# A change to a kernel

A Trainium2 kernel in raw Bass. Each change is traced through the code before it is run; then its result is given, and at the end why.

## The inputs

From the reference program:

~~~python
D_MODEL = 1024
BATCH = 1
SEQ = 512
DEPTH = 1
DEC_BATCH = 1
DEC_SEQ = 1024
PAST_LEN = 128
HEAD_DIM = 64
HQ_A = 8
HKV_A = 2
H_B = 8
D_MIX = (HQ_A + H_B) * HEAD_DIM
SPLITS = (HQ_A * HEAD_DIM,
          HQ_A * HEAD_DIM + HKV_A * HEAD_DIM,
          HQ_A * HEAD_DIM + 2 * HKV_A * HEAD_DIM,
          HQ_A * HEAD_DIM + 2 * HKV_A * HEAD_DIM + H_B * HEAD_DIM,
          HQ_A * HEAD_DIM + 2 * HKV_A * HEAD_DIM + 2 * H_B * HEAD_DIM)
D_IN = HQ_A * HEAD_DIM + 2 * HKV_A * HEAD_DIM + 3 * H_B * HEAD_DIM
WINDOW = 128
BLK = 128
ROPE_THETA = 500000.0
ROT_DIM = HEAD_DIM // 4
GRID_W = 64
NA_ROWS = 8
NA_COLS = 16
NA_QROWS = 2
N_COLBLK = GRID_W // NA_COLS
KEY_COLS = 2 * NA_COLS
N_EXPERTS = 16
CAP_FACTOR = 2
D_EXPERT = 2 * D_MODEL
RMS_EPS = 1e-6
NEG_INF = -1e30
kernel_name = "hymba_window_natten_ec_moe_encoder"
_drawn_inputs = setup_inputs
def setup_inputs(seed: int = 0) -> dict:
    key = jax.random.key(seed)
    ks = jax.random.split(key, 16)
    f32 = jnp.float32
    nrm = lambda k, shape, s: jax.random.normal(k, shape, f32) * s
    return {
        "x_prompt": nrm(ks[0], (BATCH, SEQ, D_MODEL), 1.0),
        "x_sample": nrm(ks[1], (DEC_BATCH, DEC_SEQ, D_MODEL), 1.0),
        "g_attn": 1.0 + nrm(ks[2], (DEPTH, D_MODEL), 0.01),
        "w_in": nrm(ks[3], (DEPTH, D_MODEL, D_IN), D_MODEL ** -0.5),
        "g_out_a": 1.0 + nrm(ks[4], (DEPTH, HQ_A * HEAD_DIM), 0.01),
        "g_out_b": 1.0 + nrm(ks[5], (DEPTH, H_B * HEAD_DIM), 0.01),
        "sink_a": nrm(ks[6], (DEPTH, HQ_A), 0.5),
        "rpb_b": nrm(ks[7], (DEPTH, H_B, 2 * NA_ROWS - 1, 2 * NA_COLS - 1), 0.1),
        "w_out": nrm(ks[8], (DEPTH, D_MIX, D_MODEL), D_MIX ** -0.5),
        "g_ffn": 1.0 + nrm(ks[9], (DEPTH, D_MODEL), 0.01),
        "w_router": nrm(ks[10], (DEPTH, D_MODEL, N_EXPERTS), D_MODEL ** -0.5),
        "w_gate": nrm(ks[11], (DEPTH, N_EXPERTS, D_MODEL, D_EXPERT), D_MODEL ** -0.5),
        "w_up": nrm(ks[12], (DEPTH, N_EXPERTS, D_MODEL, D_EXPERT), D_MODEL ** -0.5),
        "w_down": nrm(ks[13], (DEPTH, N_EXPERTS, D_EXPERT, D_MODEL), D_EXPERT ** -0.5),
        "g_final": 1.0 + nrm(ks[14], (D_MODEL,), 0.01),
    }
def setup_inputs(seed=0):
    import zlib
    import numpy as np
    out = dict(_drawn_inputs(seed))
    spreads = {}
    factors = {'g_attn': 3.62,
     'g_out_a': 7.271,
     'g_out_b': 17.638,
     'sink_a': 64.0,
     'g_ffn': 6.211,
     'g_final': 32.886}
    for name, (base, spread) in spreads.items():
        noise = np.random.default_rng([zlib.crc32(name.encode()), seed]).standard_normal(out[name].shape)
        drawn = base * np.exp(spread * noise) if base else spread * noise
        out[name] = __import__('jax').numpy.asarray(drawn.astype(out[name].dtype))
    for name, factor in factors.items():
        out[name] = (out[name] * factor).astype(out[name].dtype)
    return out
~~~

## The kernel

This version passes the check below. Parts that the changes do not touch are left out, as marked.

~~~python
import numpy as np
from contextlib import ExitStack
import concourse.bass as bass
from concourse import mybir
F32 = mybir.dt.float32
F32R = mybir.dt.float32r
BF16 = mybir.dt.bfloat16
U32 = mybir.dt.uint32
ACT = mybir.ActivationFunctionType
ALU = mybir.AluOpType
AX = mybir.AxisListType
P = 128
D = 1024
DT = D // P
S_TOK, P_TOK = 1024, 512
TOK = S_TOK + P_TOK
TILES = TOK // P
S_TILES = S_TOK // P
GROUP = 512
G_TILES = GROUP // P
GROUPS = TOK // GROUP
HD = 64
# ... lines 23 to 33 stand in the diff
NEG = -1e30
EXPERTS = 16
DF = 2048
FT = DF // P
S_CAP, P_CAP = 2 * S_TOK // EXPERTS, 2 * P_TOK // EXPERTS
CAP = S_CAP + P_CAP
SEGMENTS = 4
SEG_AT = 32
SEG_ROWS = SEG_AT * (SEGMENTS - 1) + EXPERTS
PROMPT_AT = 2 * SEG_AT
S_SEG, P_SEG = S_TOK // 2, P_TOK // 2
class Tokens:
    def __init__(self, sample, prompt):
        self.sample, self.prompt = sample, prompt
    def at(self, rows, chunk, first, n):
        if first < S_TOK:
            return self.sample[rows, chunk, first:first + n]
        return self.prompt[rows, chunk, first - S_TOK:first - S_TOK + n]
class Values:
    def __init__(self, sample, prompt):
        self.sample, self.prompt = sample, prompt
    def tiles(self, first, n):
        if first < S_TILES:
# ... lines 57 to 65 stand in the diff
def buffers(nc, ctx):
    def sb(name, shape, dt=F32):
        return ctx.enter_context(nc.sbuf_tensor(name, shape, dt))
    def ps(name, shape, dt=F32):
        return ctx.enter_context(nc.psum_tensor(name, shape, dt))
    def sem(name):
        return ctx.enter_context(nc.semaphore(name))
    return sb, ps, sem
def three_pass(nc, out, stationary, moving, first, last):
    (sh, sl), (mh, ml) = stationary, moving
    nc.tensor.matmul(out, sh, mh, start=first, stop=False)
    nc.tensor.matmul(out, sh, ml, start=False, stop=False)
    return nc.tensor.matmul(out, sl, mh, start=False, stop=last)
# ... lines 79 to 94 left out
def project(nc, d, keep):
    ctx = ExitStack()
    with ctx:
        sb, ps, sem = buffers(nc, ctx)
        X_SLOTS, W_SLOTS, AHEAD = 2, 3, 2
        x = sb("pj_x", [P, X_SLOTS, D])
# ... lines 101 to 108 left out
        ident = sb("pj_ident", [P, P])
        x0_hi = sb("pj_x0_hi", [P, DT, GROUP], F32R)
        x0_lo = sb("pj_x0_lo", [P, DT, GROUP], F32R)
        x_hi, x_lo = [x0_hi, keep.x1_hi, x0_hi], [x0_lo, keep.x1_lo, x0_lo]
        w = sb("pj_w", [P, W_SLOTS, D])
        w_hi = sb("pj_w_hi", [P, W_SLOTS, DT, P], F32R)
        w_lo = sb("pj_w_lo", [P, W_SLOTS, DT, P], F32R)
        cos = sb("pj_cos", [P, GROUP])
# ... lines 117 to 125 stand in the diff
        w_in = [sem(f"pj_w_in{i}") for i in range(W_SLOTS)]
        table_in = sem("pj_table_in")
# ... lines 128 to 130 left out
        normed = sem("pj_normed")
        transposed = sem("pj_transposed")
        hi_x = sem("pj_hi_x")
        lo_x = sem("pj_lo_x")
        hi_w = sem("pj_hi_w")
        lo_w = sem("pj_lo_w")
        chunk_done = sem("pj_chunk_done")
        taken = sem("pj_taken")
        shuffled = sem("pj_shuffled")
        rotated = sem("pj_rotated")
# ... lines 141 to 148 stand in the diff
                return (g + 1) * G_TILES + FIRST_PREP.index(n - after)
            return None
        @block.sync
        def _(sp):
            def load_x(t):
                if t >= X_SLOTS:
                    sp.wait_ge(normed, t - X_SLOTS + 1)
                sp.dma_start(x[:, t % X_SLOTS, :], d["x"][t // G_TILES, t % G_TILES]).then_inc(x_in[t % X_SLOTS], 16)
            def load_w(i):
                if i >= W_SLOTS:
                    sp.wait_ge(lo_w, i - W_SLOTS + 1)
                sp.dma_start(w[:, i % W_SLOTS, :], d["w_in"][i % CHUNKS]).then_inc(w_in[i % W_SLOTS], 16)
            def load_tables(g):
                if g:
# ... lines 163 to 168 stand in the diff
            load_x(1)
            load_w(0)
# ... lines 171 to 175 left out
            for i in range(N):
                g, n = divmod(i, CHUNKS)
                if i + W_SLOTS < N:
                    load_w(i + W_SLOTS)
                if next_tile(i, -1) is not None:
# ... lines 181 to 186 stand in the diff
        @block.scalar
        def _(act):
            def split(i):
                act.wait_ge(w_in[i % W_SLOTS], 16 * (i // W_SLOTS + 1))
                if i >= W_SLOTS:
                    act.wait_ge(chunk_done, i - W_SLOTS + 1)
                act.activation(w_hi[:, i % W_SLOTS, :, :].rearrange("p j c -> p (j c)"),
                               w[:, i % W_SLOTS, :], ACT.Copy).then_inc(hi_w, 1)
# ... lines 195 to 203 left out
            def high(t):
                g, c = t // G_TILES, t % G_TILES * P
                for h in range(2):
                    act.wait_ge(transposed, 2 * t + h + 1)
                    act.activation(x_hi[g][:, 4 * h:4 * h + 4, c:c + P],
                                   turn_ps[2 * (t % 2) + h][:].rearrange("p (j c) -> p j c", j=4),
                                   ACT.Copy).then_inc(hi_x, 1)
# ... lines 211 to 217 left out
            measure(3)
            for t in range(1, G_TILES):
# ... lines 220 to 247 stand in the diff
                    measure(next_tile(i, 0))
                if next_tile(i, 3) is not None:
                    high(next_tile(i, 3))
        @block.vector
        def _(dve):
# ... lines 253 to 282 left out
            for t in range(1, G_TILES):
                low(t)
            for i in range(N + 2):
                if i + AHEAD < N:
                    split(i + AHEAD)
                g, q = divmod(i - 1, CHUNKS)
# ... lines 289 to 295 stand in the diff
                    dve.wait_ge(shuffled, r + 1)
                    dve.tensor_tensor(turned[:], turned[:], sin[:], ALU.mult).then_inc(rotated, 1)
                    dve.tensor_tensor(mine, mine, cos[:], ALU.mult).then_inc(rotated, 1)
                    dve.wait_ge(rotated, 2 * r + 2)
                    dst = (keep.q.at(slice(0, P), q, g * GROUP, GROUP) if q < QA
                           else keep.k.at(slice(0, P), 0, g * GROUP, GROUP))
# ... lines 302 to 308 stand in the diff
                    norm(next_tile(i, 1))
                if next_tile(i, 3) is not None:
                    low(next_tile(i, 3))
        @block.tensor
        def _(pe):
            def turn(t):
                pe.wait_ge(normed, t + 1)
                for h in range(2):
                    if t >= 2:
                        pe.wait_ge(lo_x, 2 * (t - 2) + h + 1)
                    for j in range(4):
                        c0 = (4 * h + j) * P
                        last = nc.tensor.transpose(turn_ps[2 * (t % 2) + h][:, j * P:(j + 1) * P],
                                                   xn[:, c0:c0 + P], ident[:])
                    last.then_inc(transposed, 1)
            pe.wait_ge(const_in, 32)
            for t in range(G_TILES):
                turn(t)
            for i in range(N + 1):
# ... lines 328 to 347 stand in the diff
                    last.then_inc(v_turned, 1)
# ... lines 349 to 354 stand in the diff
BIAS_STRIPS = [0, 1, 3]
NEAR_KEYS = 12 * K_COLS
V_ROWS = P // K_COLS
NEAR_ROWS = [(0, 0, 12), (8, 4, 12), (0, 0, 8)]
GRID_H = [16, 16, 8]
V_TILES = [(0, V_ROWS * i) for i in range(4)] + [(S_TOK, V_ROWS * i) for i in range(2)]
class Window:
    def __init__(self, tile, first_key, keys, mask_at):
        self.window = True
        self.tile, self.first_key, self.keys, self.mask_at = tile, first_key, keys, mask_at
class Near:
    def __init__(self, number, kind, strip):
        self.window = False
        self.number, self.kind, self.strip = number, kind, strip
        self.group = 0 if kind < 2 else S_TOK
        self.q_row, self.k_row, rows = NEAR_ROWS[kind]
        self.keys = rows * K_COLS
        self.v_tiles = [V_TILES.index((self.group, self.k_row + V_ROWS * i)) for i in range(self.keys // P)]
def attention_blocks():
    window = []
    for first, tiles in ((0, S_TILES), (S_TILES, TILES - S_TILES)):
        for b in range(tiles):
            lo, hi = max(b - 1, 0), min(b + 1, tiles - 1)
            window.append(Window(first + b, first + lo, (hi - lo + 1) * P, (lo - b + 1) * P))
    near = [Near(3 * strip + kind, kind, strip) for strip in range(STRIPS) for kind in range(3)]
# ... lines 380 to 382 left out
def attend(nc, d, keep):
    ctx = ExitStack()
    with ctx:
        sb, ps, sem = buffers(nc, ctx)
        blocks = attention_blocks()
        units = [(b, pair, bi) for bi, b in enumerate(blocks) for pair in range(PAIRS)]
# ... lines 389 to 408 stand in the diff
            sb(f"at_{n}", [P, STATS, 2]) for n in ("top", "neg_top", "at_sink", "e_sink", "sums", "den", "rden"))
        score = [ps(f"at_score{i}", [P, 512]) for i in range(SCORES)]
# ... lines 411 to 417 stand in the diff
        scored = sem("at_scored")
        added = sem("at_added")
# ... lines 420 to 422 left out
        sink_exped = sem("at_sink_exped")
        summed = sem("at_summed")
# ... lines 425 to 433 stand in the diff
        scaled = sem("at_scaled")
        stored = [sem(f"at_stored{i}") for i in range(2)]
        block = ctx.enter_context(nc.Block())
        @block.sync
        def _(sp):
            def load_bias(n):
                b = blocks[near_start[n] // PAIRS]
# ... lines 441 to 451 stand in the diff
                    sp.dma_start(d["o"][b.tile][:, 0:512], o[:, bi % 2, :]).then_inc(stored[bi % 2], 16)
                else:
                    rows = d["o_grid"][(b.group // GRID_W) + b.q_row:(b.group // GRID_W) + b.q_row + Q_ROWS,
                                       b.strip * Q_COLS:(b.strip + 1) * Q_COLS, 512:1024]
# ... lines 456 to 483 stand in the diff
                if u >= 3:
                    v = u - 3
                    act.wait_ge(weighed, v + 1)
                    if v >= 2:
                        act.wait_ge(o_turned, v - 1)
                    act.activation(o_turn[:, v % 2, :], mixed_ps[:, 0:P], ACT.Copy).then_inc(o_copied, 1)
                if 1 <= u < N + 1:
                    v = u - 1
                    keys = units[v][0].keys
                    act.wait_ge(flipped_ps, 2 * v + 1)
                    if 2 * v >= FLIPS:
                        act.wait_ge(weighed, v - FLIPS // 2 + 1)
                    act.activation(flipped[:, 2 * v % FLIPS, 0:keys], flip_ps[0][:, 0:keys],
                                   ACT.Copy).then_inc(copied[0], 1)
                if u < N:
                    b, r = units[u][0], u % STATS
                    act.wait_ge(bounded, u + 1)
                    for h in range(2):
                        p = probs[:, (2 * u + h) % PROBS, 0:b.keys]
                        act.activation(p, p, ACT.Exp, bias=neg_top[:, r, h:h + 1],
                                       accum_out=sums[:, r, h:h + 1]).then_inc(exped, 1)
# ... lines 505 to 515 stand in the diff
            dve.tensor_scalar(neg_sink[:], sink[:], -1.0, None, ALU.mult).then_inc(negated, 1)
            dve.wait_ge(negated, 1)
            for u in range(N + 3):
                if u < N:
                    b, pair, bi = units[u]
                    r = u % STATS
                    if not b.window and pair == 0:
                        dve.wait_ge(bias_in[b.number % BIASES], 16 * (b.number // BIASES + 1))
                    for h in range(2):
                        dve.wait_ge(scored, 2 * u + h + 1)
                        if 2 * u + h >= PROBS:
                            dve.wait_ge(flipped_ps, 2 * (u - PROBS // 2 + 1))
# ... lines 528 to 546 left out
                if 1 <= u < N + 1:
# ... lines 548 to 559 left out
                    if 2 * v >= FLIPS:
                        dve.wait_ge(weighed, v - FLIPS // 2 + 1)
                    dve.tensor_copy(flipped[:, (2 * v + 1) % FLIPS, 0:keys],
                                    flip_ps[1][:, 0:keys]).then_inc(copied[1], 1)
                if u >= 3:
# ... lines 565 to 570 left out
                    if b.window:
                        dst = o[:, bi % 2, :].rearrange("p (h c e) -> p h c e", h=2, c=PAIRS)[:, :, pair, :]
                    else:
                        dst = o[:, bi % 2, pair * P:(pair + 1) * P].rearrange("p (h e) -> p h e", h=2)
# ... lines 575 to 579 left out
        def _(pe):
            pe.wait_ge(const_in, 48)
            for u in range(N + 3):
                if u < N:
                    b, pair, bi = units[u]
                    for h in range(2):
                        if 2 * u + h >= SCORES:
                            pe.wait_ge(added, 2 * u + h - SCORES + 1)
                        rows = slice(h * HD, (h + 1) * HD)
# ... lines 589 to 596 left out
                        nc.tensor.matmul(score[(2 * u + h) % SCORES][:, 0:b.keys], q, k, start=True, stop=True).then_inc(scored, 1)
                if 1 <= u < N + 1:
                    v = u - 1
                    for h in range(2):
# ... lines 601 to 603 left out
                        for c in range(0, units[v][0].keys, P):
                            last = nc.tensor.transpose(flip_ps[h][:, c:c + P],
                                                       probs[:, (2 * v + h) % PROBS, c:c + P], ident[:])
                        last.then_inc(flipped_ps, 1)
                if u >= 3:
# ... lines 609 to 612 left out
                    nc.tensor.transpose(out_ps[:, 0:P], o_turn[:, v % 2, :],
                                        ident[:]).then_inc(o_turned, 1)
                if 2 <= u < N + 2:
# ... lines 616 to 622 stand in the diff
                        pe.wait_ge(copied[h], v + 1)
                    tiles = b.keys // P
                    for i in range(tiles):
                        for h in range(2):
                            if b.window:
                                values = keep.v.tiles(b.first_key + i, 1)[:, 0, h * HD:(h + 1) * HD]
                            else:
                                slot = (len(V_TILES) * b.strip + b.v_tiles[i]) % V_SLOTS
                                values = v_near[:, slot, pair * P + h * HD:pair * P + (h + 1) * HD]
                            last = nc.tensor.matmul(mixed_ps[h * HD:(h + 1) * HD, 0:P], values,
# ... lines 633 to 647 stand in the diff
    found, placed, dropped = steps
    first, width = (PROMPT_AT, P_SEG) if prompt else (0, S_SEG)
    part, c = slice(first, first + SEG_AT + EXPERTS), slice(8 * r, 8 * r + 8)
    rows, other = (route.rows[part, i, 0:width] for i in (r % 2, 1 - r % 2))
    if done:
        dve.wait_ge(dropped, done)
    dve.max(route.best[part, c], rows).then_inc(found, 1)
    dve.wait_ge(found, done + 1)
    dve.max_index(route.at[part, c], route.best[part, c], rows).then_inc(placed, 1)
    dve.match_replace(other, route.best[part, c], rows, -2.0).then_inc(dropped, 1)
ROUTER_COLS = 32
ROUTER_PARTS = P // ROUTER_COLS
LOGITS = slice(P, P + EXPERTS)
def mix(nc, d, route):
    ctx = ExitStack()
    with ctx:
        sb, ps, sem = buffers(nc, ctx)
        HALF = D // 2
        w = sb("mx_w", [P, DT, D])
        w_hi = sb("mx_w_hi", [P, DT, D], F32R)
        w_lo = sb("mx_w_lo", [P, DT, D], F32R)
# ... lines 669 to 673 left out
        ident = sb("mx_ident", [P, P])
# ... lines 675 to 692 left out
        w_in = [sem(f"mx_w_in{i}") for i in range(DT)]
# ... lines 694 to 713 left out
        block = ctx.enter_context(nc.Block())
        @block.sync
        def _(sp):
            def load(t):
                sp.wait_ge(normed1, 2 * (t - 1))
                sp.dma_start(o[:, t % 2, :], d["o"][t]).then_inc(o_in[t % 2], 16)
                sp.wait_ge(summed, 2 * (t - 1))
                sp.dma_start(x[:, t % 2, :], d["x_tiles"][t]).then_inc(x_in[t % 2], 16)
            sp.dma_start(o[:, 0, :], d["o"][0]).then_inc(o_in[0], 16)
            sp.dma_start(gain_out[:], d["g_out"]).then_inc(const_in, 16)
            sp.dma_start(ident[:], d["ident"]).then_inc(const_in, 16)
            for j in range(DT):
                sp.dma_start(w[:, j, :], d["w_out"][j]).then_inc(w_in[j], 16)
                if j == 3:
                    sp.dma_start(o[:, 1, :], d["o"][1]).then_inc(o_in[1], 16)
            for t in range(2):
                sp.dma_start(x[:, t, :], d["x_tiles"][t]).then_inc(x_in[t], 16)
            sp.dma_start(gain_ffn[:], d["g_ffn"]).then_inc(late_in, 16)
            sp.dma_start(w_router[:], d["w_router"]).then_inc(late_in, 16)
            sp.dma_start(gather_parts[:], d["gather_parts"]).then_inc(late_in, 16)
            for t in range(TILES):
                if t + 2 < TILES:
                    load(t + 2)
                sp.wait_ge(summed, 2 * (t + 1))
                sp.dma_start(d["acc_tiles"][t], x2[:, t % 2, :]).then_inc(x2_out[t % 2], 16)
                sp.wait_ge(normed2, t + 1)
                sp.dma_start(d["h_tiles"][t], h[:, t % 2, :]).then_inc(h_out[t % 2], 16)
            for i in range(2):
                sp.wait_ge(x2_out[i], 16 * TILES // 2)
                sp.wait_ge(h_out[i], 16 * TILES // 2)
        @block.gpsimd
        def _(pool):
            pool.memset(eps[:], EPS).then_inc(ready, 1)
            pool.memset(route.rows[:, 0, :], 0.0).then_inc(ready, 1)
            pool.memset(route.best[:], 0.0).then_inc(ready, 1)
            pool.memset(route.lists[:], 0.0).then_inc(ready, 1)
        @block.scalar
        def _(act):
            squares = 0
            def square(src, dst):
                nonlocal squares
                act.wait_ge(squared, squares)
                act.activation(junk[:, 0:src.shape[-1]], src, ACT.Square, accum_out=dst).then_inc(squared, 1)
                squares += 1
            act.wait_ge(ready, 2)
            for s in range(-1, TILES + 2):
# ... lines 760 to 777 left out
                if 0 <= t < TILES:
                    for k in range(2):
# ... lines 780 to 782 left out
                        act.activation(ht[:, 4 * k:4 * k + 4, :].rearrange("p j c -> p (j c)"),
                                       bank[6 + k][:], ACT.Copy).then_inc(ht_copied, 1)
                    act.wait_ge(parted, t + 1)
                    act.activation(parts[:], bank[6][:, 0:P], ACT.Copy).then_inc(parts_copied, 1)
                t = s + 1
                if t < TILES:
                    for k in range(2):
# ... lines 790 to 792 left out
                        act.activation(m_hi[:, t % 2, 4 * k:4 * k + 4, :].rearrange("p j c -> p (j c)"),
                                       bank[k][:], ACT.Copy).then_inc(hi_m, 1)
                    if t == 0:
                        for j in range(DT):
                            act.wait_ge(w_in[j], 16)
                            act.activation(w_hi[:, j, :], w[:, j, :], ACT.Copy).then_inc(hi_w, 1)
                t = s - 2
                if 0 <= t < TILES:
# ... lines 801 to 803 left out
                    act.activation(route.rows[row:row + EXPERTS, 0, col:col + P], bank[7][0:EXPERTS, 0:P],
                                   ACT.Copy).then_inc(rowed, 1)
# ... lines 806 to 958 left out
    def __init__(self, sem, sorted_sb, mine, span, bank):
        self.steps = [sem(f"ch_{n}") for n in ("found", "placed", "dropped")]
        self.listed, self.turned, self.taken = sem("ch_listed"), sem("ch_turned"), sem("ch_taken")
        self.compared, self.moved, self.done = sem("ch_compared"), sem("ch_moved"), sem("ch_done")
        self.turned_sb, self.mine, self.span, self.bank = sorted_sb, mine, span, bank
# ... lines 964 to 967 left out
        first = (PROMPT_AT if prompt else 0) + SEG_AT * h
        part = slice(first, first + EXPERTS)
        best, at = route.best[part, 0:cap], route.at[part, 0:cap]
# ... lines 971 to 1007 left out
        last = nc.tensor.transpose(ch.bank[:, i * SEG_ROWS:(i + 1) * SEG_ROWS], route.lists[:, i, :],
                                   ident[0:SEG_ROWS, 0:SEG_ROWS])
    last.then_inc(ch.turned, 1)
WIDE = 512
HALVES = D // WIDE
ROWS4 = 4
W_COLS = ROWS4 * WIDE
# ... lines 1015 to 1018 left out
def experts(nc, d, route):
    ctx = ExitStack()
    with ctx:
        sb, ps, sem = buffers(nc, ctx)
        SLOTS, AHEAD = 4, 3
        w = sb("ex_w", [P, SLOTS, W_COLS])
        w_hi = sb("ex_w_hi", [P, SLOTS, W_COLS], F32R)
        w_lo = sb("ex_w_lo", [P, SLOTS, W_COLS], F32R)
        ident = sb("ex_ident", [P, P])
# ... lines 1028 to 1055 left out
        w_in = [sem(f"ex_w_in{i}") for i in range(SLOTS)]
        hi_w = sem("ex_hi_w")
        lo_w = sem("ex_lo_w")
        chunk_done = sem("ex_chunk_done")
# ... lines 1060 to 1067 left out
        columns = sem("ex_columns")
# ... lines 1069 to 1073 left out
        block = ctx.enter_context(nc.Block())
# ... lines 1075 to 1077 left out
        def _(sp):
            sp.dma_start(ident[:], d["ident"]).then_inc(const_in, 16)
            with sp.Fori(0, EXPERTS) as e:
                for c in range(W_CHUNKS):
                    sp.wait_ge(lo_w, e * W_CHUNKS + c + 1)
                    if c == SLOTS:
                        sp.wait_ge(gathered, (e + 1) * 32)
                    sp.dma_start(w[:, c % SLOTS, :], d["w_experts"][e, c]).then_inc(w_in[c % SLOTS], 16)
            for c in range(AHEAD):
                sp.wait_ge(lo_w, EXPERTS * W_CHUNKS + c + 1)
                sp.dma_start(w[:, c % SLOTS, :], d["w_experts"][0, c]).then_inc(w_in[c % SLOTS], 16)
# ... lines 1089 to 1183 left out
        def _(dve):
# ... lines 1185 to 1188 left out
            def low_x(fills, i):
                src, hi, lo = x_parts(i)
                dve.wait_ge(hi_x, fills + i + 1)
                dve.tensor_tensor(lo, src, hi.bitcast(F32), ALU.subtract).then_inc(lo_x, 1)
# ... lines 1193 to 1198 left out
            with dve.Fori(0, EXPERTS) as e:
                spans, halves = e * SPANS, e * HALVES
                for c in range(W_CHUNKS + 1):
# ... lines 1202 to 1213 left out
                    if c in DOWN_STEP:
# ... lines 1215 to 1219 left out
                        if k == 0:
                            dve.wait_ge(columns, FIRST_COPIES + (e + 1) * COPIES)
# ... lines 1222 to 1236 left out
        def _(pe):
            def turn_x(i):
# ... lines 1239 to 1245 left out
                last.then_inc(x_turned, 1)
            pe.wait_ge(const_in, 16)
            pe.sem_inc(chunk_done, START)
# ... lines 1249 to 1256 left out
            with pe.Fori(0, EXPERTS) as e:
                spans, halves = e * SPANS, e * HALVES
                def multiply_up(c, out):
# ... lines 1260 to 1267 left out
                    last.then_inc(chunk_done, 1)
                def multiply_down(c, out, first_row):
                    slot = c % SLOTS
                    for r in range(ROWS4):
# ... lines 1272 to 1279 left out
                        last = nc.tensor.matmul(out[1], both, lo, start=False, stop=stop)
                    last.then_inc(chunk_done, 1)
                pe.wait_ge(lo_x, (e + 1) * FILLS)
                for c in range(W_CHUNKS):
                    pe.wait_ge(lo_w, e * W_CHUNKS + c + 1 + SLOTS)
                    if c < UP_CHUNKS:
                        n, kind = divmod(c, 2)
# ... lines 1287 to 1309 left out
def finish(nc, d):
    ctx = ExitStack()
    with ctx:
        sb, ps, sem = buffers(nc, ctx)
# ... lines 1314 to 1323 left out
        block = ctx.enter_context(nc.Block())
        @block.sync
        def _(sp):
            sp.dma_start(x[:, 0, :], d["acc_tiles"][0]).then_inc(x_in[0], 16)
            sp.dma_start(gain[:], d["g_final"]).then_inc(const_in, 16)
            for t in range(1, TILES):
                sp.dma_start(x[:, t, :], d["acc_tiles"][t]).then_inc(x_in[t], 16)
            for t in range(TILES):
                sp.wait_ge(normed, t + 1)
                sp.dma_start(d["out_tiles"][t], x[:, t, :]).then_inc(stored, 16)
            sp.wait_ge(stored, 16 * TILES)
        @block.gpsimd
        def _(pool):
            pool.memset(eps[:], EPS).then_inc(eps_set, 1)
        @block.scalar
        def _(act):
            act.wait_ge(eps_set, 1)
            for t in range(TILES):
                act.wait_ge(x_in[t], 16)
                act.wait_ge(squared, t)
                act.activation(junk[:], x[:, t, :], ACT.Square, accum_out=ss[:, t:t + 1]).then_inc(squared, 1)
                act.wait_ge(squared, t + 1)
                act.activation(rt[:, t:t + 1], ss[:, t:t + 1], ACT.Sqrt, bias=eps[:],
                               scale=1.0 / D).then_inc(root, 1)
        @block.vector
        def _(dve):
            dve.wait_ge(const_in, 16)
            for t in range(TILES):
                dve.wait_ge(root, t + 1)
                inverse_root(dve, refined, t * REFINE, ss[:, t:t + 1], rt[:, t:t + 1],
                             [tmp[:, i:i + 1] for i in range(3)], rs[:, t:t + 1], 1.0 / D)
                dve.scalar_tensor_tensor(out=x[:, t, :], in0=x[:, t, :], scalar=rs[:, t:t + 1],
                                         in1=gain[:], op0=ALU.mult, op1=ALU.mult).then_inc(normed, 1)
# ... lines 1357 to 1362 stand in the diff
    d["h_tiles"] = d["h"].rearrange("(t p) e -> t p e", p=P)
    d["acc_tiles"] = d["acc"].rearrange("(t p) e -> t p e", p=P)
    d["out_tiles"] = d["out"].rearrange("(t p) e -> t p e", p=P)
# ... lines 1366 to 1379 stand in the diff
        sb, _, _ = buffers(nc, outer)
        route = Route(
            rows=sb("rows", [SEG_ROWS, 2, S_SEG]),
            best=sb("best", [SEG_ROWS, S_CAP]),
            at=sb("best_at", [SEG_ROWS, S_CAP], U32),
# ... lines 1385 to 1391 left out
def columns():
    qa0, ka0, va0 = 0, 512, 640
# ... lines 1394 to 1403 stand in the diff
    return q0 + q // Q_COLS, Q_COLS * strip + q % Q_COLS, k0 + k // K_COLS, KEY_COL[strip] + k % K_COLS
def constants():
    c = {}
    inv = np.float32(500000.0) ** (-(np.arange(ROT_HALF, dtype=np.float32) * np.float32(2.0))
                                   / np.float32(2 * ROT_HALF))
    ang = (np.arange(S_TOK, dtype=np.float32)[:, None] * inv[None, :]).astype(np.float32)
# ... lines 1410 to 1418 left out
    i, j = np.arange(P)[:, None], np.arange(3 * P)[None, :]
    c["band"] = np.where(np.abs(j - P - i) <= P, 0.0, NEG).astype(np.float32)
    c["ident"] = np.eye(P, dtype=np.float32)
    c["gather_parts"] = np.tile(np.eye(ROUTER_COLS, EXPERTS, dtype=np.float32), (ROUTER_PARTS, 1))
    return c
def layouts(i):
# ... lines 1425 to 1432 stand in the diff
        for strip in BIAS_STRIPS:
            qr, qc, kr, kc = near_positions(kind, strip)
            rs, cs = np.clip(qr - 4, 0, GRID_H[kind] - KEY_ROWS), np.clip(qc - 8, 0, GRID_W - 16)
            seen = (kr >= rs) & (kr < rs + KEY_ROWS) & (kc >= cs) & (kc < cs + 16)
            ridx = np.where(seen, kr - qr + KEY_ROWS - 1, 2 * KEY_ROWS - 1)
# ... lines 1438 to 1455 left out
def kernel(**inputs):
# ... lines 1457 to 1462 left out
    for name, value in arrays.items():
        value = np.ascontiguousarray(value)
        feeds[f"in_{name}"] = value
        d[name] = nc.dram_tensor(f"in_{name}", value.shape, mybir.dt.from_np(value.dtype),
                                 kind="ExternalInput").ap()
# ... lines 1468 to 1471 left out
~~~

## The check

Each version is built for the chip and then run in the instruction-level simulator with its race detector on. The run must end, and the outputs must be finite and agree with the reference within bounds. A version can fail by a data race, a semaphore race, a deadlock, NaN or inf, wrong values, a read of memory that it has not written, or a refusal by the build. The simulator fills memory that was never written with NaN and refuses most reads of bytes that still belong to an earlier tile. The race detector takes semaphore waits and drains, with what follows from them, as order. Queue order serves between TensorE's matmuls and transposes, except in the row-tile case below; on another engine it does not order a compute instruction's write after an earlier compute instruction's read, whatever the distance. It also counts as data races, when nothing orders them, two engines on one PSUM bank and 32-partition quadrant, reads included; two matmuls from different row tiles of one tiling mode into one bank and quadrant; and two Pool instructions in which different Q7 cores both read or both write the same 16 partitions, the cores being counted from each operand's start partition. A wait on an engine's compute instruction covers its earlier compute instructions. Most reads of SBUF or PSUM bytes last written under another tensor's name are refused, padding included.

## Change 1, to the kernel above

~~~diff
--- before.py
+++ after.py
@@ -23,11 +23,14 @@
 ROT_HALF = 8
 GRID_W = 64
 KEY_ROWS = 8
-QA, KA, QB, KB = 4, 1, 4, 4
-V_CHUNKS = 5
+QA, KA, VA, QB, KB = 4, 1, 1, 4, 4
 ROTATED = QA + KA
-CHUNKS = QA + KA + QB + KB + V_CHUNKS
-FIRST_V = CHUNKS - V_CHUNKS
+FIRST_QB = ROTATED + VA
+FIRST_KB = FIRST_QB + QB
+TURNED = FIRST_KB + KB
+VB = 4
+CHUNKS = TURNED + VB
+NEAR_WIDTH = 512
 TURN = [p + ROT_HALF if p < ROT_HALF else p - ROT_HALF if p < 2 * ROT_HALF else p for p in range(32)]
 EPS = 1e-6
 SCALE = float(HD) ** -0.5
@@ -57,9 +60,10 @@
             return self.sample[:, first:first + n, :]
         return self.prompt[:, first - S_TILES:first - S_TILES + n, :]
 class Heads:
-    def __init__(self, q, k, v, vt, x1_hi, x1_lo):
-        self.q, self.k, self.v, self.vt = q, k, v, vt
+    def __init__(self, q, k, v, flipped, x1_hi, x1_lo, near_stored):
+        self.q, self.k, self.v, self.flipped = q, k, v, flipped
         self.x1_hi, self.x1_lo = x1_hi, x1_lo
+        self.near_stored = near_stored
 class Route:
     def __init__(self, rows, best, at, lists, gates, index):
         self.rows, self.best, self.at, self.lists, self.gates, self.index = rows, best, at, lists, gates, index
@@ -117,9 +121,11 @@
         sin = sb("pj_sin", [P, GROUP])
         raw = sb("pj_raw", [P, 2, GROUP])
         turned = sb("pj_turned", [P, GROUP])
+        near = sb("pj_near", [P, G_TILES, NEAR_WIDTH])
         turn_ps = [ps(f"pj_turn{i}", [P, 512]) for i in range(4)]
         out_ps = [ps(f"pj_out{i}", [P, 512]) for i in range(2)]
         v_ps = ps("pj_v", [P, 512])
+        near_ps = [v_ps, ps("pj_near_ps", [P, 512])] + out_ps
         const_in = sem("pj_const_in")
         eps_set = sem("pj_eps_set")
         x_in = [sem(f"pj_x_in{i}") for i in range(X_SLOTS)]
@@ -141,8 +147,14 @@
         again_done = sem("pj_again_done")
         v_turned = sem("pj_v_turned")
         v_copied = sem("pj_v_copied")
+        near_done = sem("pj_near_done")
+        near_taken = sem("pj_near_taken")
         block = ctx.enter_context(nc.Block())
         N = GROUPS * CHUNKS
+        def taken_with(i):
+            g, n = divmod(i, CHUNKS)
+            return g * TURNED + n + 1
+        LAST_ORDER = [2, 3, 0, 1]
         def next_tile(i, after):
             g, n = divmod(i, CHUNKS)
             if g + 1 < GROUPS and n - after in FIRST_PREP:
@@ -163,6 +175,10 @@
                     sp.wait_ge(again_done, g * ROTATED)
                 sp.dma_start(cos[:], d["cos"][g]).then_inc(table_in, 16)
                 sp.dma_start(sin[:], d["sin"][g]).then_inc(table_in, 16)
+            def store_near(g):
+                for k, t in enumerate(LAST_ORDER):
+                    sp.wait_ge(near_taken, g * G_TILES + k + 1)
+                    sp.dma_start(d["v"][g * G_TILES + t], near[:, t, :]).then_inc(keep.near_stored, 16)
             load_x(0)
             sp.dma_start(gain[:], d["g_attn"]).then_inc(const_in, 16)
             sp.dma_start(ident[:], d["ident"]).then_inc(const_in, 16)
@@ -181,6 +197,9 @@
                     load_x(next_tile(i, -1))
                 if n == ROTATED + 3 and g + 1 < GROUPS:
                     load_tables(g + 1)
+                if n == 3 and g:
+                    store_near(g - 1)
+            store_near(GROUPS - 1)
         @block.gpsimd
         def _(pool):
             pool.memset(eps[:], EPS).then_inc(eps_set, 1)
@@ -220,28 +239,32 @@
                 high(t)
             for i in range(N + 1):
                 if 0 < i:
-                    act.wait_ge(chunk_done, i)
                     g, q = divmod(i - 1, CHUNKS)
+                    if q < CHUNKS - 1:
+                        act.wait_ge(chunk_done, i)
                     src, t0 = out_ps[(i - 1) % 2][:], g * GROUP
-                    if q < ROTATED or q == FIRST_V:
-                        slot = (q if q < ROTATED else ROTATED) % 2
-                        if q < ROTATED and g * ROTATED + q >= 2:
+                    if q <= ROTATED:
+                        if g * ROTATED + q >= 2:
                             act.wait_ge(again_done, g * ROTATED + q - 1)
-                        elif q == FIRST_V:
-                            act.wait_ge(again_done, (g + 1) * ROTATED)
-                        act.activation(raw[:, slot, :], src, ACT.Copy,
+                        act.activation(raw[:, q % 2, :], src, ACT.Copy,
                                        scale=SCALE if q < QA else 1.0).then_inc(taken, 1)
-                    elif q < ROTATED + QB:
-                        dst = keep.q.at(slice(0, P), QA + q - ROTATED, t0, GROUP)
+                    elif q < FIRST_KB:
+                        dst = keep.q.at(slice(0, P), QA + q - FIRST_QB, t0, GROUP)
                         act.activation(dst.rearrange("p (s r c) -> p r s c", s=STRIPS, r=Q_ROWS),
                                        src.rearrange("p (r s c) -> p r s c", s=STRIPS, r=Q_ROWS),
                                        ACT.Copy, scale=SCALE).then_inc(taken, 1)
-                    elif q < FIRST_V:
-                        act.activation(keep.k.at(slice(0, P), KA + q - ROTATED - QB, t0, GROUP), src,
+                    elif q < TURNED:
+                        act.activation(keep.k.at(slice(0, P), KA + q - FIRST_KB, t0, GROUP), src,
                                        ACT.Copy).then_inc(taken, 1)
-                    else:
-                        act.activation(keep.vt.at(slice(0, P), q - FIRST_V - 1, t0, GROUP), src,
-                                       ACT.Copy).then_inc(taken, 1)
+                    elif q == CHUNKS - 1:
+                        if g:
+                            act.wait_ge(keep.near_stored, 16 * G_TILES * g)
+                        for k, t in enumerate(LAST_ORDER):
+                            if k < G_TILES - 1:
+                                act.wait_ge(near_done, g * (G_TILES - 1) + k + 1)
+                            else:
+                                act.wait_ge(chunk_done, i)
+                            act.activation(near[:, t, :], near_ps[t][:], ACT.Copy).then_inc(near_taken, 1)
                 if i + AHEAD < N:
                     split(i + AHEAD)
                 if next_tile(i, 0) is not None:
@@ -289,7 +312,7 @@
                 if i > 0 and q < ROTATED and g < GROUPS:
                     r = g * ROTATED + q
                     mine = raw[:, q % 2, :]
-                    dve.wait_ge(taken, i)
+                    dve.wait_ge(taken, taken_with(i - 1))
                     dve.stream_shuffle(turned[:], mine, TURN).then_inc(shuffled, 1)
                     if q == 0:
                         dve.wait_ge(table_in, g * 32 + 32)
@@ -302,7 +325,7 @@
                     dve.tensor_tensor(dst, mine, turned[:], ALU.add).then_inc(again_done, 1)
                     dve.wait_ge(again_done, r + 1)
                 g, q = divmod(i - 2, CHUNKS)
-                if q == FIRST_V and g < GROUPS:
+                if q == ROTATED and g < GROUPS:
                     dve.wait_ge(v_turned, g + 1)
                     dve.tensor_copy(keep.v.tiles(g * G_TILES, G_TILES), v_ps[:].rearrange("p (t c) -> p t c", t=G_TILES)).then_inc(v_copied, 1)
                 if next_tile(i, 1) is not None:
@@ -328,20 +351,41 @@
                 g, n = divmod(i, CHUNKS)
                 if i < N:
                     pe.wait_ge(lo_w, i + 1)
-                    if i >= 2:
-                        pe.wait_ge(taken, i - 1)
                     if n == 0:
                         pe.wait_ge(lo_x, (g + 1) * (2 * G_TILES))
                     s = i % W_SLOTS
-                    for j in range(DT):
-                        last = three_pass(nc, out_ps[i % 2][:], (w_hi[:, s, j, :], w_lo[:, s, j, :]),
-                                          (x_hi[g][:, j, :], x_lo[g][:, j, :]), j == 0, j == DT - 1)
+                    if n < TURNED:
+                        if n >= 2:
+                            pe.wait_ge(taken, taken_with(i - 2))
+                        elif g:
+                            pe.wait_ge(near_taken, (g - 1) * G_TILES + n + 1)
+                        for j in range(DT):
+                            last = three_pass(nc, out_ps[i % 2][:], (w_hi[:, s, j, :], w_lo[:, s, j, :]),
+                                              (x_hi[g][:, j, :], x_lo[g][:, j, :]), j == 0, j == DT - 1)
+                    else:
+                        m = n - TURNED
+                        if m == 0:
+                            pe.wait_ge(v_copied, g + 1)
+                            if g:
+                                pe.wait_ge(near_taken, g * G_TILES)
+                        for t in LAST_ORDER if m == VB - 1 else range(G_TILES):
+                            if m == 0 and t >= 2:
+                                pe.wait_ge(taken, taken_with(g * CHUNKS + TURNED - 4 + t))
+                            c = slice(t * P, (t + 1) * P)
+                            for j in range(2):
+                                k = 2 * m + j
+                                hi, lo = (x[:, s, 4 * j:4 * j + 4, :].rearrange("p j c -> p (j c)") for x in (w_hi, w_lo))
+                                last = three_pass(nc, near_ps[t][:], (x_hi[g][:, k, c], x_lo[g][:, k, c]), (hi, lo),
+                                                  k == 0, k == DT - 1)
+                            if m == VB - 1 and t != LAST_ORDER[-1]:
+                                last.then_inc(near_done, 1)
                     last.then_inc(chunk_done, 1)
                 g, q = divmod(i - 1, CHUNKS)
-                if q == FIRST_V:
-                    pe.wait_ge(taken, i)
+                if q == ROTATED:
+                    pe.wait_ge(taken, taken_with(i - 1))
                     if g:
                         pe.wait_ge(v_copied, g)
+                        pe.wait_ge(near_taken, g * G_TILES)
                     for t in range(G_TILES):
                         c = slice(t * P, (t + 1) * P)
                         last = nc.tensor.transpose(v_ps[:, c], raw[:, ROTATED % 2, c], ident[:])
@@ -349,6 +393,7 @@
                 if next_tile(i, 2) is not None:
                     turn(next_tile(i, 2))
 WINDOW_KEYS = 3 * P
+FLIPS = 6
 PAIRS = 4
 STRIPS, Q_ROWS, Q_COLS, K_COLS = 4, 8, 16, 32
 KEY_COL = [0, 8, 24, 32]
@@ -389,20 +434,15 @@
         N = len(units)
         window_units = [sum(x[0].window for x in units[:u]) for u in range(N)]
         near_start = {b.number: PAIRS * bi for bi, b in enumerate(blocks) if not b.window}
-        PROBS, STATS, FLIPS, BIASES, V_SLOTS, SCORES = 6, 4, 6, 3, 2 * len(V_TILES), 3
-        v_step = {}
-        for n in range(STRIPS * len(V_TILES)):
-            strip, i = divmod(n, len(V_TILES))
-            v_step[near_start[3 * (strip - 1) + i // 2] + 1 + 2 * (i % 2) if strip else n] = n
+        PROBS, STATS, BIASES, V_SLOTS, SCORES = 6, 4, 3, 2 * len(V_TILES), 3
         bias = sb("at_bias", [P, BIASES, 2 * PAIRS, NEAR_KEYS])
         band = sb("at_band", [P, WINDOW_KEYS])
         sink = sb("at_sink", [P, 2 * PAIRS])
         neg_sink = sb("at_neg_sink", [P, 2 * PAIRS])
         ident = sb("at_ident", [P, P])
-        v_stage = sb("at_v_stage", [P, 2, PAIRS, P])
         v_near = sb("at_v_near", [P, V_SLOTS, PAIRS * P])
         probs = sb("at_probs", [P, PROBS, NEAR_KEYS])
-        flipped = sb("at_flipped", [P, FLIPS, NEAR_KEYS])
+        flipped = keep.flipped
         o = sb("at_o", [P, 2, 512])
         o_turn = sb("at_o_turn", [P, 2, P])
         top, neg_top, at_sink, e_sink, sums, den, rden = (
@@ -411,7 +451,6 @@
         flip_ps = [ps(f"at_flip{h}", [P, 512]) for h in range(2)]
         mixed_ps = ps("at_mixed", [P, 512])
         out_ps = ps("at_out", [P, 512])
-        v_ps = ps("at_v", [P, 512])
         const_in = sem("at_const_in")
         bias_in = [sem(f"at_bias_in{i}") for i in range(BIASES)]
         negated = sem("at_negated")
@@ -425,9 +464,7 @@
         inverted = sem("at_inverted")
         flipped_ps = sem("at_flipped_ps")
         copied = [sem("at_copied_act"), sem("at_copied_dve")]
-        v_staged = sem("at_v_staged")
-        v_turned = sem("at_v_turned")
-        v_copied = sem("at_v_copied")
+        v_in = [sem(f"at_v_in{i}") for i in range(2)]
         weighed = sem("at_weighed")
         o_copied = sem("at_o_copied")
         o_turned = sem("at_o_turned")
@@ -441,11 +478,19 @@
                 slot, strip = n % BIASES, BIAS_STRIPS.index(1 if b.strip == 2 else b.strip)
                 sp.dma_start(bias[:, slot, :, 0:b.keys],
                              d["near_bias"][b.kind, strip][:, :, 0:b.keys]).then_inc(bias_in[slot], 16)
+            def load_values(strip):
+                for i, (group, row) in enumerate(V_TILES):
+                    first = group // GRID_W + row
+                    rows = d["v_grid"][first:first + V_ROWS, KEY_COL[strip]:KEY_COL[strip] + K_COLS, :]
+                    sp.dma_start(v_near[:, (len(V_TILES) * strip + i) % V_SLOTS, :], rows).then_inc(v_in[strip % 2], 16)
             sp.dma_start(ident[:], d["ident"]).then_inc(const_in, 16)
             sp.dma_start(band[:], d["band"]).then_inc(const_in, 16)
             sp.dma_start(sink[:], d["sink"]).then_inc(const_in, 16)
             for n in range(BIASES):
                 load_bias(n)
+            sp.wait_ge(keep.near_stored, 16 * TILES)
+            load_values(0)
+            load_values(1)
             for bi, b in enumerate(blocks):
                 sp.wait_ge(scaled, PAIRS * (bi + 1))
                 if b.window:
@@ -456,28 +501,10 @@
                     sp.dma_start(rows, o[:, bi % 2, :]).then_inc(stored[bi % 2], 16)
                     if b.number + BIASES < len(near_start):
                         load_bias(b.number + BIASES)
+                    if b.kind == 2 and b.strip + 2 < STRIPS:
+                        load_values(b.strip + 2)
             for i in range(2):
                 sp.wait_ge(stored[i], 16 * len(blocks) // 2)
-        @block.gpsimd
-        def _(pool):
-            def stage_v(n):
-                strip, i = divmod(n, len(V_TILES))
-                t0 = V_TILES[i][0] + V_TILES[i][1] * GRID_W
-                if n >= 2:
-                    pool.wait_ge(v_turned, n - 1)
-                for c in range(PAIRS):
-                    src = keep.vt.at(slice(0, P), c, t0, V_ROWS * GRID_W).rearrange("p (r c) -> p r c", c=GRID_W)
-                    pool.tensor_copy(v_stage[:, n % 2, c, :].rearrange("p (r c) -> p r c", c=K_COLS),
-                                     src[:, :, KEY_COL[strip]:KEY_COL[strip] + K_COLS]).then_inc(v_staged, 1)
-            step_of = {n: u for u, n in v_step.items()}
-            for u in range(N):
-                for n in step_of:
-                    if u == (step_of[n - 2] + 1 if n >= 2 else 0):
-                        stage_v(n)
-        def v_slots_free(eng, n):
-            if n >= V_SLOTS:
-                last_block = 3 * (n // len(V_TILES) - 1) - 1
-                eng.wait_ge(weighed, near_start[last_block] + PAIRS)
         @block.scalar
         def _(act):
             for u in range(N + 3):
@@ -505,11 +532,6 @@
                     if b.window:
                         act.wait_ge(sink_at, window_units[u] + 1)
                         act.activation(e_sink[:, r, :], at_sink[:, r, :], ACT.Exp).then_inc(sink_exped, 1)
-                if u in v_step:
-                    n = v_step[u]
-                    act.wait_ge(v_turned, n + 1)
-                    v_slots_free(act, n)
-                    act.activation(v_near[:, n % V_SLOTS, :], v_ps[:], ACT.Copy).then_inc(v_copied, 1)
         @block.vector
         def _(dve):
             dve.wait_ge(const_in, 48)
@@ -616,7 +638,7 @@
                     v = u - 2
                     b, pair, bi = units[v]
                     if not b.window and pair == 0:
-                        pe.wait_ge(v_copied, len(V_TILES) * (b.strip + 1))
+                        pe.wait_ge(v_in[b.strip % 2], 16 * len(V_TILES) * (b.strip // 2 + 1))
                     if v >= 1:
                         pe.wait_ge(o_copied, v)
                     for h in range(2):
@@ -633,15 +655,6 @@
                                                     flipped[:, (2 * v + h) % FLIPS, i * P:(i + 1) * P],
                                                     start=i == 0, stop=i == tiles - 1, tile_position=(0, h * HD))
                     last.then_inc(weighed, 1)
-                if u in v_step:
-                    n = v_step[u]
-                    if n >= 1:
-                        pe.wait_ge(v_copied, n)
-                    pe.wait_ge(v_staged, PAIRS * (n + 1))
-                    for c in range(PAIRS):
-                        last = nc.tensor.transpose(v_ps[:, c * P:(c + 1) * P], v_stage[:, n % 2, c, :],
-                                                   ident[:])
-                    last.then_inc(v_turned, 1)
 S_ROUNDS, P_ROUNDS = S_CAP // 8, P_CAP // 8
 EARLY_ROUNDS = {TILES - 2: 3, TILES - 1: 3, TILES: 4}
 def take_best(dve, route, steps, done, prompt, r):
@@ -1357,6 +1370,8 @@
 def program(nc, d):
     d["o"] = nc.dram_tensor("o_scratch", [TILES, P, D], F32, kind="Internal").ap()
     d["o_grid"] = d["o"].rearrange("t (r c) e -> (t r) c e", c=GRID_W)
+    d["v"] = nc.dram_tensor("v_scratch", [TILES, P, NEAR_WIDTH], F32, kind="Internal").ap()
+    d["v_grid"] = d["v"].rearrange("t (r c) e -> (t r) c e", c=GRID_W)
     d["h"] = nc.dram_tensor("h_scratch", [TOK, D], F32, kind="Internal").ap()
     d["acc"] = nc.dram_tensor("acc_scratch", [TOK, D], F32, kind="Internal").ap()
     d["x_tiles"] = d["x"].rearrange("g t p e -> (g t) p e")
@@ -1366,14 +1381,16 @@
     with ExitStack() as outer:
         sb, _, _ = buffers(nc, outer)
         q_s, k_s = sb("q_s", [P, QA + QB, S_TOK]), sb("k_s", [P, KA + KB, S_TOK])
-        v_s, vt_s = sb("v_s", [P, S_TILES, P]), sb("vt_s", [P, V_CHUNKS - 1, S_TOK])
+        v_s = sb("v_s", [P, S_TILES, P])
+        near_stored = outer.enter_context(nc.semaphore("near_stored"))
         with ExitStack() as early:
             early_sb, _, _ = buffers(nc, early)
             x1_hi = early_sb("x1_hi", [P, DT, GROUP], F32R)
             x1_lo = early_sb("x1_lo", [P, DT, GROUP], F32R)
         q_p, k_p = sb("q_p", [P, QA + QB, P_TOK]), sb("k_p", [P, KA + KB, P_TOK])
-        v_p, vt_p = sb("v_p", [P, TILES - S_TILES, P]), sb("vt_p", [P, V_CHUNKS - 1, P_TOK])
-        keep = Heads(Tokens(q_s, q_p), Tokens(k_s, k_p), Values(v_s, v_p), Tokens(vt_s, vt_p), x1_hi, x1_lo)
+        v_p = sb("v_p", [P, TILES - S_TILES, P])
+        flipped = sb("at_flipped", [P, FLIPS, NEAR_KEYS])
+        keep = Heads(Tokens(q_s, q_p), Tokens(k_s, k_p), Values(v_s, v_p), flipped, x1_hi, x1_lo, near_stored)
         project(nc, d, keep)
         attend(nc, d, keep)
     with ExitStack() as outer:
@@ -1394,10 +1411,9 @@
     qb0, kb0, vb0 = 768, 1280, 1792
     span = lambda a, n=P: list(range(a, a + n))
     out = [span(qa0 + HD * c, HD) + span(qa0 + HD * (c + 4), HD) for c in range(QA)]
-    out += [span(ka0)]
+    out += [span(ka0), span(va0)]
     out += [span(qb0 + P * c) for c in range(QB)] + [span(kb0 + P * c) for c in range(KB)]
-    out += [span(va0)] + [span(vb0 + P * c) for c in range(V_CHUNKS - 1)]
-    return np.array(out)
+    return np.array(out), np.array(span(vb0, NEAR_WIDTH))
 def near_positions(kind, strip):
     q0, k0, _ = NEAR_ROWS[kind]
     q, k = np.arange(P)[:, None], np.arange(NEAR_KEYS)[None, :]
@@ -1425,8 +1441,10 @@
     a = {}
     x = np.concatenate([i["x_sample"][0], i["x_prompt"][0]])
     a["x"] = x.reshape(GROUPS, G_TILES, P, D)
-    w = i["w_in"][0].reshape(DT, P, -1)[:, :, columns()]
-    a["w_in"] = w.transpose(2, 1, 0, 3).reshape(CHUNKS, P, D)
+    w = i["w_in"][0].reshape(DT, P, -1)
+    turned, near = columns()
+    near = w[:, :, near].reshape(VB, DT // VB, P, NEAR_WIDTH).transpose(0, 2, 1, 3).reshape(VB, P, D)
+    a["w_in"] = np.concatenate([w[:, :, turned].transpose(2, 1, 0, 3).reshape(TURNED, P, D), near])
     table = np.pad(i["rpb_b"][0], ((0, 0), (0, 1), (0, 0)), constant_values=np.float32(NEG))
     bias = []
     for kind in range(len(NEAR_ROWS)):
~~~

### Trace

1. Hunks in order.
- Constants: VA, FIRST_QB=6, FIRST_KB=10, TURNED=14, VB=4, CHUNKS=18.
- `Heads`: drops vt, gains flipped and near_stored.
- `project` buffers: `near` [P,4,512], an eighth PSUM bank `pj_near_ps`, list `near_ps`, semaphores near_done and near_taken, helper `taken_with`.
- Sync: `store_near`. Scalar: new evacuation. Vector: changed indices. Tensor: near matmuls with x stationary.
- `attend`: FLIPS moves out; v_stage, v_ps, v_step and the Pool block go; `v_in` and `load_values` arrive.
- `program`: DRAM `v_scratch`, outer semaphore, outer `at_flipped`.
- Host: column order and weight layout.

2. Host layout. CHUNKS was 4+1+4+4+5=18 and is now 14+4=18, so FIRST_PREP positions keep their range. `columns()` gives q 0-3, ka 4, va 5, qb 6-9, kb 10-13, matching the ACT branches. The near weights reshape to (4,2,P,512), then to P,(j,512). Chunk m holds k=2m+j at columns 512j. The kernel reads `w_hi[:, s, 4*j:4*j+4, :]`, which is columns 512j to 512j+511, with `k = 2 * m + j`. These agree.

3. New matmul operands. Stationary is [128,128] F32R, moving is [128,512] F32R, and the output is one fp32 bank. `three_pass` puts stationary hi with lo and lo with hi; both arguments are (hi, lo) pairs. Start is k==0, stop is k==7, and each t has its own bank, so no start clears another group's bits. PSUM: 4 turn + 2 out + v + near = 8 banks, exactly full.

4. Counting `taken`. ACT increments it for q=0..13 only, 14 per group. `taken_with(i)` = 14g+n+1. Group 1's q=0 is increment 15, and `taken_with(18)`=15. DVE waits `taken_with(i - 1)`, the same chunk. The V transpose at i=24 (q=5, g=1) waits for 20, the V copy's own increment.

5. PSUM reuse, banks out0 and out1. Near t=2 waits `taken_with(g*18+12)`, a chunk in out_ps[0], which is near_ps[2]. Near t=3 waits for n=13, which is out_ps[1]. For the next group, n=0 waits near_taken 4(g-1)+1, the copy of t=2 by LAST_ORDER, and n=1 waits for +2, which is t=3. For n≥2 the wait is for chunk i-2. For g=1: waits 1, 2, then taken 15. In g=1 each trip from n=0 to n=13 has its own wait.

6. Banks v_ps and near. In group 0, m=0 waits v_copied 1. DVE copies at its trip i=7, whose inputs do not need chunk 14. In group 1 the V transposes wait v_copied 1 and near_taken 4; then m=0 waits v_copied 2 and near_taken 4. The ACT readers and DVE readers of v_ps never meet.

7. Last near chunk. PE increments near_done after t=2,3,0 (3g+1..3g+3) and chunk_done after t=1. ACT waits the same order, with `chunk_done, i` for k=3. At i=54, g=2: near_done 7, 8, 9, chunk_done 54. `range(N + 1)` reaches it.

8. Was a needed wait dropped on raw? The old code waited `again_done, (g+1)*ROTATED` at the V chunk. Now group 1's q=0 writes slot 0, last used by q=4 of group 0, which needs again_done 5, yet the printed wait is for 4. The suspicion is real on that line alone. However, ACT first waits chunk_done 19; PE issued that chunk after `lo_w` 19; DVE makes lo_w 19 in split(18) at trip 16, after `dve.wait_ge(again_done, r + 1)` at trip 5. The chain closes it.

9. Slot 1 of raw. V at q=5 waits again_done 4, which is r=3, its last user. The next writer is q=1 of group 1, after chunk_done 20, which PE finishes after the V transposes that read slot 1; a wait on a TensorE instruction covers its earlier ones.

10. The x tiles now have readers through n=17. Group 2 preparation rewrites x0 after `transposed` from turns that PE issues in group 1, so group 0's near matmuls are covered.

11. `near` buffer. ACT in group g waits near_stored 64g, with exactly 4g DMAs issued by then, since group g's stores need near_taken beyond 4g. The Trainium skill warns that DMAs sharing a semaphore can fill a partial count; here each wait is for the full total, so nothing later can supply it. Deadlock: sync reaches store_near(0) at i=21, needing near_taken 4 from ACT trip 18; that trip needs w up to 20, loaded earlier. ACT trip 36 needs those stores. No cycle.

12. Stores of group 2 outlive `project`. Do attend's early loads (ident, band, sink, three bias slots), issued before `near_stored, 16 * TILES`, hit `pj_near`? Attend's tensors: bias 36 KiB, band 1.5, sinks and ident about 0.6, v_near 24, probs 9, o 4, o_turn 1: about 76.3 KiB with statistics. In `project`, `near` starts after at least 8+0.5+32+36+4+4+2=86.5 KiB, before counting unseen lines. Both begin at the same base, so no attend tensor touches it.

13. Outer space. The x1 pair is 32 KiB; q_p 16, k_p 10, v_p 2, flipped 9 = 37 KiB cover it, so project's tensors lie above x1. The total falls: 16+8 KiB of vt leave, 9+8 arrive. q_p, k_p and v_p are written in group 2, after chunk_done of group 2 or v_turned 3, hence after PE's x1 reads. `at_flipped` is written only in attend, over 0:keys, and read within that, under its own name.

14. DRAM v. `store_near` writes d["v"][4g+t] in full; attend waits for 192 = 16·12. The source [4,32,512] against a [128,512] tile has the shape relation of the passing o_grid store. Token r·32+c on partitions and feature on columns match what the matmul reads as `pair * P + h * HD`. The last rows are 16+4..16+7 of 24, in bounds.

15. v_near reuse. Strip 2 goes to slots 0-5 after `scaled` of strip 0, kind 2, which follows weighed. v_in[0] reaches 96 then 192; PE waited for 96 before strip 2's loads could be issued. The unpack of five names matches five values. Removing Pool takes v_staged, v_turned and v_copied with it, and no printed line still uses them. The block merging order is left out; load_bias by number implies rising numbers.

16. Weighing. No fault is found. The riskiest accesses are the raw slot 0 write in step 8, closed by `pe.wait_ge(lo_w, i + 1)` with chunk_done, and the in-flight near store, closed by address. Remaining risk lies in unseen lines. The forecast is a pass.

Verdict before the run: it passes the check (chance of passing: 85 in 100).

### Result

The version passed the check. It also gave the right result on a Trainium2 chip.

## Why change 1 passed

A near version failed with a data race:

~~~text
RaceCondition: Single-core race (core 0)
WRITE(x1_lo) without proper synchronization with prior op WRITE(pj_x) that updates pj_x_in0 to 64, but this WRITE only waited on pj_x_in0 >= 48. The prior op is SDMA packets on HWDGE queue of SP (qSPDynamicHW) engines 0,1,2,3,4,5,6,7,8,9,10,11,12,13,14,15 (#22 on engine 0).
Prior Instruction I-88 :  SP DMACopy wait:S[pj_normed]>=5 out=[dt.float32@pj_x_set:[[2048, 128], [1, 1024]]] in=[dt.float32@in_x_set+786432:[[1024, 128], [1, 1024]]] queue=qSPDynamicHW mode=Copy oob_is_err=True cce_op=AluOpType.bypass single_packet=False ant_dge_precooked=True  update:S[pj_x_in0]+=16
[cut]
~~~

From that version to this one:

~~~diff
--- before.py
+++ after.py
@@ -61,6 +61,6 @@
         return self.prompt[:, first - S_TILES:first - S_TILES + n, :]
 class Heads:
-    def __init__(self, q, k, v, x1_hi, x1_lo, near_stored):
-        self.q, self.k, self.v = q, k, v
+    def __init__(self, q, k, v, flipped, x1_hi, x1_lo, near_stored):
+        self.q, self.k, self.v, self.flipped = q, k, v, flipped
         self.x1_hi, self.x1_lo = x1_hi, x1_lo
         self.near_stored = near_stored
@@ -313,5 +313,5 @@
                     r = g * ROTATED + q
                     mine = raw[:, q % 2, :]
-                    dve.wait_ge(taken, i)
+                    dve.wait_ge(taken, taken_with(i - 1))
                     dve.stream_shuffle(turned[:], mine, TURN).then_inc(shuffled, 1)
                     if q == 0:
@@ -394,4 +394,5 @@
                     turn(next_tile(i, 2))
 WINDOW_KEYS = 3 * P
+FLIPS = 6
 PAIRS = 4
 STRIPS, Q_ROWS, Q_COLS, K_COLS = 4, 8, 16, 32
@@ -434,5 +435,5 @@
         window_units = [sum(x[0].window for x in units[:u]) for u in range(N)]
         near_start = {b.number: PAIRS * bi for bi, b in enumerate(blocks) if not b.window}
-        PROBS, STATS, FLIPS, BIASES, V_SLOTS, SCORES = 6, 4, 6, 3, 2 * len(V_TILES), 3
+        PROBS, STATS, BIASES, V_SLOTS, SCORES = 6, 4, 3, 2 * len(V_TILES), 3
         bias = sb("at_bias", [P, BIASES, 2 * PAIRS, NEAR_KEYS])
         band = sb("at_band", [P, WINDOW_KEYS])
@@ -442,5 +443,5 @@
         v_near = sb("at_v_near", [P, V_SLOTS, PAIRS * P])
         probs = sb("at_probs", [P, PROBS, NEAR_KEYS])
-        flipped = sb("at_flipped", [P, FLIPS, NEAR_KEYS])
+        flipped = keep.flipped
         o = sb("at_o", [P, 2, 512])
         o_turn = sb("at_o_turn", [P, 2, P])
@@ -1389,5 +1390,6 @@
         q_p, k_p = sb("q_p", [P, QA + QB, P_TOK]), sb("k_p", [P, KA + KB, P_TOK])
         v_p = sb("v_p", [P, TILES - S_TILES, P])
-        keep = Heads(Tokens(q_s, q_p), Tokens(k_s, k_p), Values(v_s, v_p), x1_hi, x1_lo, near_stored)
+        flipped = sb("at_flipped", [P, FLIPS, NEAR_KEYS])
+        keep = Heads(Tokens(q_s, q_p), Tokens(k_s, k_p), Values(v_s, v_p), flipped, x1_hi, x1_lo, near_stored)
         project(nc, d, keep)
         attend(nc, d, keep)
~~~

The weak place is the overlay of `x1_hi` and `x1_lo`. Their stack closes before the prompt tensors are allocated, so 32 KiB of live buffers lie under whatever comes next. `project` still writes and reads them for group 1, and their writes, made during the chunks of group 0, go on while `pj_x` is being reloaded. By the code, the tensors placed over them must fill at least 32 KiB before `project` allocates `pj_x`.

The old kernel had q_p 16, k_p 10, v_p 2 and vt_p 8: 36 KiB. This change removes vt_p and leaves 28. The line `flipped = sb("at_flipped", [P, FLIPS, NEAR_KEYS])`, placed before `project`, adds 6·384·4 bytes, or 9 KiB, making 37.

The near version allocated that tensor inside `attend`. There `pj_x` slot 0, 4 KiB long, fell on bytes 28 to 32 KiB, the last 4 KiB of `x1_lo`. The message names that pair. I-88 loads tile 6 (offset 786432 is 6·131072) into slot 0 and raises `pj_x_in0` to 64, after waiting for `pj_normed` 5. The write of `x1_lo` had waited only for 48, which is tile 4's load. Slot reuse was ordered for `pj_x`, and nothing ordered it against `x1_lo`. The diff also replaces `dve.wait_ge(taken, i)`. In group 0 both forms ask for the same value, so that line has no part in this race; at i=19 the old form asks for 19, while ACT stops at 16 until `again_done` reaches 6, so by the code it would also deadlock. The tensors now over x1 are written in group 2 or in `attend`, after the x1 matmuls.

The trace in hindsight. The forecast was right. Step 13 decided it: "q_p 16, k_p 10, v_p 2, flipped 9 = 37 KiB cover it, so project's tensors lie above x1". The recount agrees, and the near version fails exactly where that sum is 28. Step 16 ranked other accesses as riskiest and left this one out. The pass agrees with the raw slot 0 chain of step 8 and the address argument of step 12, whose 86.5 KiB recounts correctly. Step 15 rested on the left-out block order.

To carry over. When a change removes or moves a tensor allocated over buffers whose scope has closed but which are still in use, add up in bytes what now covers them, and name the first later tensor that could fall on them.
